# A change to a kernel

A Trainium2 kernel in raw Bass. Each change is traced through the code before it is run; then its result is given, and at the end why.

## The inputs

From the reference program:

~~~python
D_MODEL = 1024
BATCH = 1
SEQ = 256
DEPTH = 2
DEC_BATCH = 8
DEC_SEQ = 8
PAST_LEN = 2048
PAGE_SIZE = 128
N_EVEN = (DEPTH + 1) // 2
N_ODD = DEPTH // 2
RET_HEADS = 4
RET_DK = D_MODEL // 8
RET_DV = D_MODEL // 8
ML_HEADS = 4
ML_DK = D_MODEL // 8
ML_DV = D_MODEL // 8
ML_CONV = 4
HG_HEADS = 8
HG_DK = D_MODEL // 8
HG_DV = D_MODEL // 8
D_FF = 2816
N_EXPERTS = 8
TOP_K = 2
D_FF_EXPERT = 2816
RET_CHUNK = 128
ML_CHUNK = 128
HG_CHUNK = 16
ROPE_BASE = 10000.0
EPS = 1e-6
FORGET_BIAS_LO = 3.0
FORGET_BIAS_HI = 6.0
RET_W = RET_HEADS * RET_DV
ML_W = ML_HEADS * ML_DV
HG_W = HG_HEADS * HG_DV
AB_SPLITS = (RET_HEADS * RET_DK, RET_HEADS * RET_DK, RET_W, RET_W,
             ML_HEADS * ML_DK, ML_HEADS * ML_DK, ML_W, ML_W, ML_HEADS, ML_HEADS)
AB_IN = sum(AB_SPLITS)
C_SPLITS = (HG_HEADS * HG_DK, HG_HEADS * HG_DK, HG_W, HG_W)
C_IN = sum(C_SPLITS)
kernel_name = 'hybrid_retnet_mlstm_hgrn2_moe_step'
~~~

The reference program's inputs, by name, type and shape:

~~~text
x_prompt: float32 [1, 256, 1024]
x_sample: float32 [8, 8, 1024]
state_ret: float32 [1, 8, 4, 128, 128]
state_mlstm_c: float32 [1, 8, 4, 128, 128]
state_mlstm_n: float32 [1, 8, 4, 128]
state_mlstm_m: float32 [1, 8, 4]
state_conv: float32 [1, 8, 3, 1024]
state_hgrn: float32 [1, 8, 8, 128, 128]
ln_mix: float32 [2, 1024]
ln_ffn: float32 [2, 1024]
ln_final: float32 [1024]
w_in_ab: float32 [1, 1024, 4104]
b_gates_ab: float32 [1, 8]
conv_w_ab: float32 [1, 4, 1024]
conv_b_ab: float32 [1, 1024]
ret_gn: float32 [1, 512]
ml_gn: float32 [1, 512]
w_out_ab: float32 [1, 1024, 1024]
w_in_c: float32 [1, 1024, 4096]
hg_lower: float32 [2, 1024]
hg_gn: float32 [1, 1024]
w_out_c: float32 [1, 1024, 1024]
w_ffn_gate: float32 [1, 1024, 2816]
w_ffn_up: float32 [1, 1024, 2816]
w_ffn_down: float32 [1, 2816, 1024]
w_router: float32 [1, 1024, 8]
b_router: float32 [1, 8]
w_moe_gate: float32 [1, 8, 1024, 2816]
w_moe_up: float32 [1, 8, 1024, 2816]
w_moe_down: float32 [1, 8, 2816, 1024]
~~~

## The kernel

This version passes the check below. Parts that the changes do not touch are left out, as marked.

~~~python
import math
from contextlib import ExitStack
import numpy as np
import concourse.bass as bass
from concourse import mybir
F32 = mybir.dt.float32
I32 = mybir.dt.int32
F32R = mybir.dt.float32r
ALU = mybir.AluOpType
ACT = mybir.ActivationFunctionType
AX = mybir.AxisListType
P = 128
D = 1024
KD = D // P
TP = 256
NB, TS = 8, 8
SMP = NB * TS
NT = TP + SMP
BLK = [(0, 128), (128, 128), (256, 64)]
H4 = 4
HG = 8
DH = 128
# ... lines 23 to 38 left out
CHW = [1024, 1024, 768]
NCH = 3
NUNIT = 35
SLOT_OF = [int(s) for s in "01230123012301230123012301230120312"]
# ... lines 43 to 51 left out
AB_STEPS = [(w.rstrip("0123456789"), int("0" + w.lstrip("abcdefghijklmnopqrstuvwxyz_"))) for w in """
    rq x0 x1 x2 x3 x4 x5 x6 x7 carry gates rk rope0 rope1 columns rv score0 score1 mq0 mq1 along weigh0 mq2 along weigh1 conv0 center0 conv1
    silu0 mq3 state0 wh wl wh state1 conv2 wl score2 conv3 silu1 mk0 mk1 silu2 wh silu3 score3 weigh2 mk2
    along weigh3 silu4 wl state2 conv4 mv0 conv5 mk3 state3 conv6 wh silu5 shift4 wh mv1 wl silu6 mv2 mv3
    conv7 center1 silu7 wl mv4 score4 mv5 mo0 weigh4 wh shift5 wl mo1 state4 score5 wh center2 wl mo2
    finish4 weigh5 finish5 center3 center4 conv_out rg0 state5 center5 var0 root0 shift6 score6 mo3 weigh6
    mix0 mix1 wh mix2 gate0 wl rg1 shift7 finish6 score7 mix3 gate1 wh state6 mix4 mix5 wl center6 weigh7
    rg2 finish7 gate2 rg3 center7 gate3 h4 h5 state7 h0 h1 h2 h3
""".split()]
# ... lines 61 to 69 stand in the diff
    xend1 wh g4 lb8 kend1 wh wl g5 turn4 turn5 silug0 out4 sq4 gate0 out5 sq5 wl gate1 state4 varc0 rootc0
    turn6 gate2 gate3 state5 turn7 g6 out6 sq6 silug1 mixc0 mixc1 mixc2 mixc3 h0 h1 h2 h3 out7 sq7 gate4 gate5
    mixc4 mixc5 h4 h5 varc1 rootc1 g7 state6 silug2 gate6 gate7 mixc6 h6 mixc7 h7 wh wl state7
""".split()]
CONST = {}
# ... lines 75 to 91 left out
def constants():
# ... lines 93 to 105 left out
    half = DH // 2
    inv = (10000.0 ** (-(np.arange(half, dtype=np.float32) / np.float32(half)).astype(np.float64))).astype(np.float32)
# ... lines 108 to 111 left out
    scale = DH ** -0.5
# ... lines 113 to 118 left out
    for h, g in enumerate(GAMMA):
        decay[:, h, :TP] = np.where(t >= s, g ** np.maximum(t - s, 0), 0) * scale
        decay[:SMP, h, TP:] = np.where(same, g ** np.maximum(t8 - s8, 0), 0) * scale
        qdec[:, h, :] = (g ** (np.arange(SMP) % TS + 1.0))[None, :] * scale
# ... lines 123 to 153 left out
def trunk_kernel(nc, A, O):
    with ExitStack() as ctx:
# ... lines 156 to 158 left out
        def S(name):
            if name not in sems:
                sems[name] = ctx.enter_context(nc.semaphore(name))
            return sems[name]
# ... lines 163 to 199 left out
        K = region(2560, KD, NT)
        G = region(5120, KD, NT)
        GC = region(18176, KD, NT)
        V = region(7680, 3, D)
# ... lines 204 to 217 left out
        CUM = region(5120, KD, NT)
        LV = [[region(18176 + (2 * s + i) * 4 * NT, 4, NT) for i in range(2)] for s in range(2)]
# ... lines 220 to 247 left out
        WH = [parts(f"w_hi_{i}", at, UNIT) for i, at in enumerate(SLOT_AT)]
        WL = [parts(f"w_lo_{i}", at + UNIT, UNIT) for i, at in enumerate(SLOT_AT)]
# ... lines 250 to 273 left out
        step = -1
# ... lines 275 to 278 left out
        SRC = small[:, 0:24].rearrange("p (c r h) -> p c r h", c=3, r=2)
# ... lines 280 to 282 left out
        LB = small[:, 128:136]
        OMLB = small[:, 136:144]
# ... lines 285 to 292 left out
        TOTAL = sb("TOTAL", [P, HG])
# ... lines 294 to 326 left out
        RTOK = sb("RTOK", [P, 3])
# ... lines 328 to 372 left out
        def after_empty(eng, name):
            kind, n = ticket[name]
            eng.wait_ge(emptied[kind], n + 1)
        L_FIRST, L_SAMPLE, L_SECOND = slice(0, P), slice(P, P + SMP), slice(P + SMP, NT)
# ... lines 377 to 380 left out
        def level_halves(L, X, j):
            m = 1 << j
            a, b = blocks(X[:, :, 0:P], j), blocks(X[:, :, P:TP], j)
            early, late = blocks(L[:, :, L_FIRST], j), blocks(L[:, :, L_SECOND], j)
# ... lines 385 to 389 left out
            else:
                both, out = blocks(X[:, :, P:NT], j), blocks(L[:, :, 0:P + SMP], j)
                firsts.append((out[:, :, :, 0:m], both[:, :, :, 0:m], both[:, :, :, m - 1:m]))
                s, out = blocks(X[:, :, TP:NT], j), blocks(L[:, :, L_SAMPLE], j)
# ... lines 394 to 397 left out
        def _(pe):
            mm = nc.tensor.matmul
            part = {"act": "act", "dve": "dve", "tile": "act"}
            def open_bank(kind, ahead=0):
                kind = part[kind]
                n = count[kind] + ahead
                b = bank_of(kind, n)
                if b.name in user_of:
                    before, m = user_of[b.name]
                    pe.wait_ge(emptied[before], m + 1)
                return b
            def close_bank(kind, ins, name):
                kind = part[kind]
                assert name not in ticket
                n = count[kind]
                ticket[name] = (kind, n)
                user_of[bank_of(kind, n).name] = (kind, n)
                count[kind] += 1
                ins.then_inc(filled[kind], 1)
# ... lines 417 to 420 left out
            def used_unit(key, kind, name):
                unit_read[place[key]] = (filled[ticket[name][0]], ticket[name][1] + 1)
# ... lines 423 to 426 left out
            def tile_parts(w, cols, src, kind, name, ks, ready=None):
                b = open_bank(kind)
                for k in range(ks):
# ... lines 430 to 433 left out
                    if k == ks - 1:
                        close_bank(kind, ins, name)
# ... lines 436 to 448 left out
            def token_tiles(w, src, key, tag):
                for i, (t0, tn) in enumerate(BLK):
                    b = open_bank("dve")
                    for k in range(KD):
                        ins = product3(b[0:tn, 0:256], [x[:, k, t0:t0 + tn] for x in src], [x[:, k, :] for x in w],
                                       k == 0, k == KD - 1)
                    close_bank("dve", ins, (tag, key[2], i))
# ... lines 456 to 468 stand in the diff
                unit_read[place[key]] = (S("half_used"), h + 1)
            def group_tiles(src, c, first):
                for half in range(2):
                    key = ("ab", c, half)
                    w = need_unit(*key)
                    for j in range(4):
                        b = open_bank("act", j if half == 0 else 0)
                        for q in range(4):
                            k = 4 * half + q
# ... lines 478 to 481 left out
                        if half == 1:
                            close_bank("act", ins, ("ab", c, j))
                        elif first and j == 0:
                            first_tiles(range(KD // 2, KD))
                    if half == 0:
                        ins.then_inc(S("half_used"), 1)
                        half_used(key)
                    else:
                        used_unit(key, "act", ("ab", c, 3))
            def group_tokens(src, c, tag):
                for half in range(2):
                    key = ("ab", c, half)
                    w = need_unit(*key)
                    for i, (t0, tn) in enumerate(BLK):
                        b = open_bank("dve", i if half == 0 else 0)
                        for q in range(4):
                            k = 4 * half + q
                            ins = product3(b[0:tn, :], [x[:, k, t0:t0 + tn] for x in src], [x[:, q, :] for x in w],
                                           k == 0, k == KD - 1)
                        if half == 1:
                            close_bank("dve", ins, (tag, i))
                    if half == 0:
                        ins.then_inc(S("half_used"), 1)
                        half_used(key)
                    else:
                        used_unit(key, "dve", (tag, 2))
            SUMMED = {"n1": 0, "n2": KD - 1, "n3": 2 * (KD - 1)}
            def mean_squares(tag):
                b = open_bank("act")
# ... lines 511 to 515 left out
                else:
                    pe.wait_ge(S("squares_summed"), SUMMED[tag] + KD - 1)
                    total = SQF[tag][:, 0, :]
                    if tag == "n2":
# ... lines 520 to 523 left out
                close_bank("act", ins, (tag, "ms"))
            def token_roots(tag):
                pe.wait_ge(S(tag + "_scale"), 1)
                b = open_bank("act")
                for i, (t0, tn) in enumerate(BLK):
                    ins = mm(b[0:tn, i:i + 1], rsq[0:1, t0:t0 + tn], ones[0:1, 0:1], start=True, stop=True)
                close_bank("act", ins, (tag, "rt"))
            def center(u):
# ... lines 532 to 535 left out
                b = open_bank("act")
                ins = mm(b[:, 0:NT], C("center"), OR[:, u, :], start=True, stop=True)
                close_bank("act", ins, ("cen", u))
            def head_variances(tag, g):
                b = open_bank("act")
# ... lines 541 to 547 left out
                close_bank("act", ins, (tag, "var", g))
            def head_scale(tag, u):
                g = 0 if u in HEADS[0] else 1
                pe.wait_ge(S(tag + "_scales"), g + 1)
                b = open_bank("dve" if g == 0 else "act")
# ... lines 553 to 782 left out
            for m in range(KD):
                b = open_bank("dve")
                for half in range(2):
                    w = need_unit("fd", m, half)
                    for q in range(FT // 2):
                        k = FT // 2 * half + q
# ... lines 789 to 792 left out
                    if half == 0:
                        ins.then_inc(S("fd_half_used"), 1)
                        unit_read[place[("fd", m, 0)]] = (S("fd_half_used"), m + 1)
                close_bank("dve", ins, ("fd", m))
                used_unit(("fd", m, 1), "dve", ("fd", m))
            HC = (HH, HL_C)
            def same_scores(s):
                pe.wait_ge(S("hgrn_k"), 4 * s + 4)
# ... lines 801 to 804 left out
                for h in range(4 * s, 4 * s + 4, 2):
                    b = open_bank("dve")
                    for j in range(2):
                        for i in range(2):
                            at = slice(i * P, (i + 1) * P)
                            ins = mm(b[:, (2 * j + i) * P:(2 * j + i + 1) * P], K[:, h + j, at], Q[:, h + j, at],
                                     start=True, stop=True)
                    close_bank("dve", ins, ("diag", h))
                b = open_bank("dve")
                for h in range(4):
                    ins = mm(b[0:SMP, h * SMP:(h + 1) * SMP], K[:, 4 * s + h, TP:NT], Q[:, 4 * s + h, TP:NT],
                             start=True, stop=True)
                close_bank("dve", ins, ("diag", s, "s"))
            def level_scores(s, j):
                L = LV[s][j % 2]
                pe.wait_ge(S(f"level_mul{s}"), 8 - j)
                if j == 7:
                    b = open_bank("dve")
                    for h in range(4):
                        ins = mm(b[:, h * P:(h + 1) * P], L[:, h, L_FIRST], L[:, h, L_SECOND], start=True, stop=True)
                    close_bank("dve", ins, ("lv", s, j))
                    return
                b = open_bank("dve")
                for h in range(4):
                    ins = mm(b[:, h * P:(h + 1) * P], L[:, h, L_FIRST], L[:, h, L_SECOND],
                             start=True, stop=True)
                close_bank("dve", ins, ("lv", s, j, "p") if j < 3 else ("lv", s, j))
                if j < 3:
                    b = open_bank("dve")
                    for h in range(4):
                        ins = mm(b[0:SMP, h * SMP:(h + 1) * SMP], L[:, h, L_SAMPLE], L[:, h, L_SAMPLE], start=True, stop=True)
                    close_bank("dve", ins, ("lv", s, j))
            part.update(tile="tail_dve")
            for n, (name, u) in enumerate(C_STEPS):
                if name in C_GROUP:
# ... lines 840 to 842 left out
                    def tile_done(key=key, name=("c", name, u)):
                        if name[2] % 2:
                            used_unit(key, "dve", name)
# ... lines 846 to 855 left out
                elif name == "ms":
                    mean_squares("n2")
                elif name == "rt":
                    token_roots("n2")
                elif name == "v":
                    key = ("c", 4 + u // 6, u // 3 % 2)
                    token_block(need_unit(*key), HC, key, ("V", 1, u // 6), u % 3)
                elif name in ("la", "lb"):
                    if u == 0:
                        same_scores("ab".index(name[1]))
                    else:
                        level_scores("ab".index(name[1]), 8 - u)
                elif name == "turn":
                    pe.wait_ge(S("hgrn_kend"), u // 4 + 1)
# ... lines 870 to 875 stand in the diff
                    state_prompt(1, u)
                    piece_along(state_samples(1, u))
            projection_out("oc", (HH_O, HL_O), "hn1")
            pe.wait_ge(S("router_in"), 32)
            b = open_bank("dve")
# ... lines 881 to 887 left out
            close_bank("dve", ins, "logit_rows")
            token_roots("n3")
            pe.wait_ge(S("logits_ready"), 1)
            b = open_bank("dve")
            for i, (t0, tn) in enumerate(BLK):
                ins = nc.tensor.transpose(b[0:tn, i * NE:(i + 1) * NE], LGT[:, t0:t0 + tn], ident[0:NE, 0:NE])
            close_bank("dve", ins, "logits")
            for i, (t0, tn) in enumerate(BLK):
                for g in range(2):
                    b = open_bank("act")
                    for k in range(4):
                        ins = nc.tensor.transpose(b[0:tn, k * P:(k + 1) * P], U_R[:, 4 * g + k, t0:t0 + tn], ident)
                    close_bank("act", ins, ("hn", i, g))
            pe.wait_ge(S("chosen"), 1)
            b = open_bank("dve")
            for i, (t0, tn) in enumerate(BLK):
# ... lines 904 to 906 left out
            for i, (t0, tn) in enumerate(BLK):
                ins = mm(b[:, 3 * NE:4 * NE], ones[0:tn, :], SELM[0:tn, i, :], start=(i == 0), stop=(i == 2))
            close_bank("dve", ins, "ranks")
            after_empty(pe, "ranks")
            after_empty(pe, ("hn", 2, 1))
            def spread():
                for g in range(2):
                    for m in range(4):
                        at = slice((4 * g + m) * P, (4 * g + m + 1) * P)
                        ins = nc.tensor.transpose(banks[g][:, m * CAP:(m + 1) * CAP], XS[:, at], ident)
                    ins.then_inc(S("xg_full"), 1)
            def first_block():
                pe.wait_ge(S("first_slots"), 3)
                for g in range(2):
                    for m in range(4):
                        at = slice((4 * g + m) * P, (4 * g + m + 1) * P)
                        for i, (t0, tn) in enumerate(BLK):
# ... lines 924 to 930 left out
            def residual(i):
                t0, tn = BLK[i]
# ... lines 933 to 936 left out
            def expert_round(it, last):
                def gate_or_up(kind, c, q):
# ... lines 939 to 946 left out
                    wh, wl = [w[SLOT_OF[p]][:, 0:unit_size(p)].rearrange("p (k n) -> p k n", n=CHW[c]) for w in (WH, WL)]
                    for j in range(2):
                        k = 2 * q + j
                        for g, at in bank_columns(c):
                            out = banks[(0 if kind == "g" else 2) + g][:, 0:at.stop - at.start]
                            ins = product3(out, (XGH[:, k, :], XGL[:, k, :]), (wh[:, j, at], wl[:, j, at]),
# ... lines 953 to 960 left out
                def down(c, r):
# ... lines 962 to 967 left out
                    wh, wl = [w[SLOT_OF[p]][:, :].rearrange("p (j n) -> p j n", n=D) for w in (WH, WL)]
# ... lines 969 to 1005 left out
        def _(sp):
# ... lines 1007 to 1011 left out
            def load_dense(n):
                if n >= DSTAGE:
                    sp.wait_ge(S("dense_split"), n - DSTAGE + 1)
                key, c, half = plan[n]
# ... lines 1016 to 1025 left out
                elif key == "ab" and c in WIDE:
                    for k in range(4 * half, 4 * half + 4, 2):
                        src = w_ab[:, k:k + 2, c * 512:(c + 1) * 512]
                        sp.dma_start(v[:, k - 4 * half:k - 4 * half + 2, :], src).then_inc(sem, 16)
# ... lines 1030 to 1102 left out
        def _(act):
            tick = {"n": 0}
            act_step = S("act_step")
            def step(ins):
                tick["n"] += 1
                ins.then_inc(act_step, 1)
                return tick["n"]
            def take(name):
                after_fill(act, name)
                kind, n = ticket[name]
                assert kind in ("act", "tail_act")
                held["kind"] = kind
                return bank_of(kind, n)
            held = {"kind": "act"}
            def free(ins):
                ins.then_inc(emptied[held["kind"]], 1)
# ... lines 1119 to 1126 left out
            def split_dense():
# ... lines 1128 to 1133 left out
                fn(unit_flat(n, DWH), unit_flat(n, DST), ACT.Copy).then_inc(S("dense_hi"), 1)
            def high_of(tag, src, k, hi):
                act.wait_ge(S(tag + "_value"), k + 1)
                fn(hi[:, k, :], src[:, k, :], ACT.Copy).then_inc(S(tag + "_hi"), 1)
# ... lines 1138 to 1157 left out
            fn(RS[:, :], RS[:, :], ACT.Sqrt, scale=1.0 / D, bias=C("eps")).then_inc(S("token_roots"), 1)
            free(fn(prm[:, :], take("prm")[:, 0:NPRM], ACT.Copy))
            def first_high(k):
# ... lines 1161 to 1163 left out
                fn(HH[:, k, :], b[:, 0:NT], ACT.Copy, scale=prow("ln_mix", k)).then_inc(S("n0_hi"), 1)
# ... lines 1165 to 1173 left out
            fn(WGH[:, :, 32:GROW], wgate[:, :, H4:2 * H4], ACT.Copy).then_inc(S("wgate_hi"), 1)
# ... lines 1175 to 1191 left out
            def gate_rows():
# ... lines 1193 to 1198 left out
                fn(Z_R, Z_R, ACT.Identity, bias=gbias[:, 1:2]).then_inc(S("gate_rows"), 1)
# ... lines 1200 to 1202 left out
                fn(L_R, L_R, ACT.Ln, bias=1.0).then_inc(S("gate_rows"), 1)
                act.wait_ge(S("gate_exps_in"), 1)
                fn(wprow[0:H4, :], wprow[0:H4, :], ACT.Exp).then_inc(S("gate_exps"), 1)
                fn(WE_R, WE_R, ACT.Exp).then_inc(S("gate_exps"), 1)
# ... lines 1207 to 1242 left out
            def mixed_high(out, src, u):
                hi = {"mix0": HH, "mix1": HH_O}[out]
                fn(hi[:, u, :], src[:, u, :], ACT.Copy).then_inc(S(out + "_hi"), 1)
# ... lines 1246 to 1249 left out
            def shift(u):
# ... lines 1251 to 1258 left out
                fn(WB[0:SMP, 384:448], WB[0:SMP, 384:448], ACT.Exp,
                   bias=SRC[0:SMP, 2, 0, h:h + 1]).then_inc(S("w_exp"), 1)
            for name, u in AB_STEPS:
                if name in ("rq", "rk"):
                    split_dense()
                    for h in range(4):
                        if h == 3 and name == "rk":
                            split_dense()
                        free(fn((Q, K)[GROUP[name]][:, h, :], take(("ab", GROUP[name], h))[:, 0:NT], ACT.Copy))
# ... lines 1268 to 1279 left out
                elif name == "wh":
                    split_dense()
                elif name == "carry":
                    b = take("carry")
                    act.wait_ge(S("history_zero"), 1)
                    fn(CARRY.rearrange("p k n -> p (k n)"), b[:, 0:192], ACT.Copy)
                    free(fn(NS0, b[:, 192:224], ACT.Copy))
# ... lines 1287 to 1309 left out
                elif name == "h":
# ... lines 1311 to 1313 left out
                    else:
                        after_empty(act, ("hn0", "scale", u))
# ... lines 1316 to 1327 left out
            for u in HEADS[1]:
                after_empty(act, ("hn0", "scale", u))
                mixed_high("mix0", OR, u)
            free(fn(NTO[:, :], take("n_out")[0:36, 0:P], ACT.Copy))
# ... lines 1332 to 1335 left out
            fn(LBT[:, 0:2, :], LBT[:, 0:2, :], ACT.Exp).then_inc(S("lb_exp"), 1)
            projected_out("oab", "n1", U_F, HH_F)
            root("n1")
            for f in range(FT + 1):
                if f > 0:
                    after_empty(act, ("fu", f - 1))
                    fn(FTH[:, f - 1, :], SG[:, (f - 1) % NSG, :], ACT.Copy).then_inc(S("ff_hi"), 1)
# ... lines 1343 to 1346 left out
            for k in range(KD):
                split_dense()
                if k < KD - 1:
                    split_dense()
                squares("n2", lambda k: act.wait_ge(S("fd_added"), k + 1), (k,))
# ... lines 1352 to 1363 stand in the diff
                    fn(chunks, chunks, ACT.Exp).then_inc(S(f"level_exp{s}"), 1)
                else:
                    fn(L[:, :, :], L[:, :, :], ACT.Exp).then_inc(S(f"level_exp{s}"), 1)
            for name, u in C_STEPS:
                if name in ("f", "q") and u < 4:
                    after_empty(act, ("c", name, u))
                    if name == "f":
                        fn(K[:, u, :], K[:, u, :], ACT.Sigmoid).then_inc(S("f_sigmoid"), 1)
                    else:
                        fn(Q[:, u, :], Q[:, u, :], ACT.Silu).then_inc(S("q_silu"), 1)
                elif name == "rt":
# ... lines 1375 to 1385 stand in the diff
                elif name == "silu":
                    after_empty(act, ("c", "q", 7))
                    fn(Q[:, 4:8, :], Q[:, 4:8, :], ACT.Silu).then_inc(S("q_silu"), 1)
                elif name == "silug":
                    at = (slice(0, 4), slice(4, 6), slice(6, 8))[u]
                    after_empty(act, ("c", "g", at.stop - 1))
                    fn(GC[:, at, :], GC[:, at, :], ACT.Silu).then_inc(S("g_silu"), 1)
                elif name in ("xa", "xb"):
# ... lines 1394 to 1401 stand in the diff
                        after_fill(act, ("ss", 1, u - 2, 1))
                    keys(1, u, None)
                elif name == "out":
                    free(fn(OH[:, u, :], take(("num", 1, u))[:, 0:NT], ACT.Copy))
                elif name == "sq":
# ... lines 1407 to 1410 left out
                elif name == "h":
                    after_fill(act, ("hn1", "var", 0 if u in HEADS[0] else 1))
                    after_empty(act, ("hn1", "scale", u))
# ... lines 1414 to 1418 left out
            b = take(("n3", "rt"))
            fn(RTOK[:, 0:2], b[:, 0:2], ACT.Copy)
            free(fn(RTOK[0:SMP, 2:3], b[0:SMP, 2:3], ACT.Copy))
            after_empty(act, ("n3", "rt"))
            for i, (t0, tn) in enumerate(BLK):
                for g in range(2):
                    free(fn(HN[0:tn, i, g * 512:(g + 1) * 512], take(("hn", i, g))[0:tn, :], ACT.Copy,
                            scale=RTOK[0:tn, i:i + 1]))
            act.wait_ge(S("router_diff"), 1)
            fn(GATE[:, :, :], GATE[:, :, :], ACT.Exp).then_inc(S("router_exp"), 1)
            def split_high(done, p, k):
# ... lines 1430 to 1432 left out
                fn(WH[SLOT_OF[p]][:, 0:unit_size(p)], STAGE[:, s, 0:unit_size(p)], ACT.Copy).then_inc(S("unit_hi"), 1)
            def tokens_high(k, g, first):
                act.wait_ge(S("xg_full"), k + g + 1)
                hi = XGH[:, 4 * g:4 * g + 4, :].rearrange("p k n -> p (k n)")
                fn(hi, banks[first + g][:, :], ACT.Copy).then_inc(S("xg_high"), 1)
# ... lines 1438 to 1447 left out
            def expert_round(it, last):
# ... lines 1449 to 1457 left out
                def turned(c):
                    act.wait_ge(S("t_full"), it * NCH + c + 1)
                    for g, at in bank_columns(c):
                        ins = fn(ATH[:, AT_AT[c] + at.start:AT_AT[c] + at.stop], banks[6 + g][:, 0:at.stop - at.start], ACT.Copy)
                    ins.then_inc(S("at_hi"), 1)
                for p in range(NU):
# ... lines 1464 to 1470 left out
                    if p == NU - 1 and last:
# ... lines 1472 to 1474 left out
                        fn(YS[:, 0:512], banks[4][:, :], ACT.Copy).then_inc(S("last_rows"), 1)
                    elif p == NU - 1:
                        act.wait_ge(S("unit_used"), it * NU + CREDIT + NU)
                        act.wait_ge(S("rows_written"), it * 16 + 16 * (NZERO + 1))
                        for g in range(2):
                            ins = fn(YS[:, g * 512:(g + 1) * 512], banks[4 + g][:, :], ACT.Copy)
# ... lines 1481 to 1494 left out
            for i, (t0, tn) in enumerate(BLK):
# ... lines 1496 to 1498 left out
                fn(SS[0:tn, i:i + 1], SS[0:tn, i:i + 1], ACT.Sqrt, scale=1.0 / D, bias=C("eps", tn)).then_inc(
# ... lines 1500 to 1504 left out
        def _(dve):
# ... lines 1506 to 1508 left out
            def step(ins):
                tick["n"] += 1
                ins.then_inc(dve_step, 1)
                dve.wait_ge(dve_step, tick["n"])
            def take(name):
                after_fill(dve, name)
                kind, n = ticket[name]
                assert kind in ("dve", "tail_dve") or "scale" in name
                held["kind"] = kind
                return bank_of(kind, n)
            held = {"kind": "dve"}
            def pad_values():
                v.memset(V[SMP:P, 2, :], 0.0)
# ... lines 1522 to 1525 left out
            def free(ins):
                ins.then_inc(emptied[held["kind"]], 1)
            split = iter(range(NDENSE))
            def split_dense():
# ... lines 1530 to 1533 left out
                v.tensor_tensor(unit_flat(n, DWL), unit_flat(n, DST), unit_flat(n, DWH).bitcast(F32),
                                ALU.subtract).then_inc(S("dense_split"), 1)
            def low(tag, k, src, lo, hi=HH):
                dve.wait_ge(S(tag + "_hi"), k + 1)
                v.tensor_tensor(lo[:, k, :], src[:, k, :], hi[:, k, :].bitcast(F32), ALU.subtract).then_inc(
                    S(tag + "_h"), 1)
            def mixed_low(out, src, u, lo, place):
                dve.wait_ge(S(out + "_hi"), place + 1)
                hi = {"mix0": HH, "mix1": HH_O}[out]
                v.tensor_tensor(lo[:, u, :], src[:, u, :], hi[:, u, :].bitcast(F32), ALU.subtract).then_inc(
# ... lines 1544 to 1588 left out
                    free(v.tensor_copy(V[0:tn, i, 512 * c:512 * (c + 1)], take((("V", 0, c), i))[0:tn, :]))
# ... lines 1590 to 1664 left out
            def mlstm_score(u):
# ... lines 1666 to 1681 left out
                v.tensor_tensor(wps, qe, n0.to_broadcast([P, NB, TS]), ALU.mult).then_inc(S("qn"), 1)
# ... lines 1683 to 1716 left out
            for name, u in AB_STEPS:
# ... lines 1718 to 1736 left out
                elif name == "mv":
                    half, i = u // 3, u % 3
                    tn, at = BLK[i][1], 512 + 256 * half
                    free(v.tensor_copy(V[0:tn, i, at:at + 256], take((("V", 0, 1), half, i))[0:tn, 0:256]))
# ... lines 1741 to 1769 left out
                elif name == "gate":
                    after_empty(dve, ("hn0", "scale", u))
# ... lines 1772 to 1802 left out
            v.tensor_tensor(LBT[:, 0, :], bound[:, 0, :], LBT[:, 2, :], ALU.subtract)
            v.tensor_tensor(LBT[:, 1, :], bound[:, 1, :], LBT[:, 2, :], ALU.subtract).then_inc(S("lb_max"), 1)
# ... lines 1805 to 1807 left out
            step(v.tensor_tensor(LB, LBT[:, 1, :], LBT[:, 2, :], ALU.mult))
            step(v.tensor_scalar(OMLB, LB, -1.0, 1.0, ALU.mult, ALU.add))
            dve.wait_ge(S("stores"), 16 * 6)
            projected_out("oab", "n1", 0, U_F, HL_F, HH_F)
            for f in range(FT + 1):
# ... lines 1813 to 1819 left out
                if f > 0:
                    dve.wait_ge(S("ff_hi"), f)
                    v.tensor_tensor(FTL[:, f - 1, :], SG[:, (f - 1) % NSG, :], FTH[:, f - 1, :].bitcast(F32),
                                    ALU.subtract).then_inc(S("ff_ready"), 1)
# ... lines 1824 to 1828 left out
            for k in range(KD):
# ... lines 1830 to 1835 left out
                gained("n2", 8, k, U_C)
                if k > 0:
                    low("n2", k - 1, U_C, HL_C)
                if k > 1:
                    add_squares("n2", k - 1)
                if k < KD - 1:
                    split_dense()
            low("n2", KD - 1, U_C, HL_C)
# ... lines 1844 to 1862 stand in the diff
                for out, c, ref in firsts:
                    ins = v.tensor_tensor(out, ref.to_broadcast(list(c.shape)), c, ALU.subtract)
# ... lines 1865 to 1870 stand in the diff
                    v.tensor_tensor(L[:, :, L_FIRST], L[:, :, L_FIRST], K[:, at, 0:P], ALU.mult).then_inc(S(f"level_mul{s}"), 1)
                    return
                for out, q, _ in level_halves(L, Q[:, at, :], j)[1]:
                    v.tensor_tensor(out, out, q, ALU.mult)
                for out, k, _ in level_halves(L, K[:, at, :], j)[0]:
# ... lines 1876 to 1879 left out
            def level_scores(s, j):
# ... lines 1881 to 1886 left out
                mask = level[:, j, :].bitcast(mybir.dt.uint32).unsqueeze(1).to_broadcast([P, 4, P])
                b = take(("lv", s, j, "p") if j < 3 else ("lv", s, j))
                free(v.copy_predicated(both, mask, b[:, :].rearrange("p (h n) -> p h n", n=P)))
                if j < 3:
                    b = take(("lv", s, j))
                    mask = slevel[:, j, :].bitcast(mybir.dt.uint32).unsqueeze(1).to_broadcast([SMP, 4, SMP])
                    free(v.copy_predicated(PH[0:SMP, 4 * s:4 * s + 4, 384:448], mask,
                                           b[0:SMP, 0:4 * SMP].rearrange("p (h n) -> p h n", n=SMP)))
                if j == 0:
                    below = C("below").bitcast(mybir.dt.uint32).unsqueeze(1).to_broadcast([P, 4, P])
                    after_empty(dve, ("lv", s, 0, "p"))
                    step(v.copy_predicated(PH[:, 4 * s:4 * s + 4, 0:P], below, both))
                    zero = ZERO[:, 0:P].unsqueeze(1).to_broadcast([P, 4, P])
                    v.copy_predicated(both, below, zero).then_inc(S("chunks_parted"), 1)
            def same_scores(s):
                for h in range(4 * s, 4 * s + 4, 2):
                    b = take(("diag", h))
                    for q in range(2):
                        both = PH[:, h + q, 0:384].rearrange("p (i n) -> p i n", n=P)[:, 0:3:2, :]
                        ins = v.tensor_tensor(both, b[:, 2 * q * P:2 * (q + 1) * P].rearrange("p (i n) -> p i n", n=P),
                                              ident.unsqueeze(1).to_broadcast([P, 2, P]), ALU.mult)
                    free(ins)
                b = take(("diag", s, "s"))
                free(v.tensor_tensor(PH[0:SMP, 4 * s:4 * s + 4, 384:448],
                                     b[0:SMP, 0:4 * SMP].rearrange("p (h n) -> p h n", n=SMP),
                                     ident[0:SMP, 0:SMP].unsqueeze(1).to_broadcast([SMP, 4, SMP]), ALU.mult))
            for name, u in C_STEPS:
                if name in C_GROUP:
                    b = take(("c", name, u))
                    if name == "g" and u < 4:
                        after_fill(dve, ("lv", 0, 0))
                    dst = {"f": K, "q": Q, "g": GC}[name]
# ... lines 1919 to 1942 stand in the diff
                    level_products(s, 7 - u)
                elif name in ("da", "db"):
                    s = "ab".index(name[1])
                    if u > 1:
                        after_fill(dve, ("lv", s, 9 - u))
                    level_differences(s, 7 - u)
                elif name in ("la", "lb"):
                    s = "ab".index(name[1])
                    if u == 0:
                        same_scores(s)
                    else:
                        level_scores(s, 8 - u)
                elif name == "end":
# ... lines 1956 to 1966 stand in the diff
                                    ALU.subtract).then_inc(S("end_diff"), 1)
                elif name == "kend":
                    at = slice(4 * u, 4 * u + 4)
                    dve.wait_ge(S("end_exp"), 2 * u + 2)
                    v.tensor_tensor(K[:, at, :], K[:, at, :], LV[u][1][:, :, :], ALU.mult).then_inc(S("hgrn_kend"), 1)
# ... lines 1972 to 2002 left out
            for i in range(3):
                other = LG[:, i, :].unsqueeze(1).to_broadcast([P, NE, NE])
                me = LG[:, i, :].unsqueeze(2).to_broadcast([P, NE, NE])
# ... lines 2006 to 2009 left out
            step(v.tensor_tensor(CM2[:, :, :], CM2[:, :, :], C("tie").unsqueeze(1).to_broadcast([P, 3, 64]), ALU.mult))
# ... lines 2011 to 2013 left out
            v.tensor_tensor(GATE[:, :, :], LG[:, :, :], V1[:, :].unsqueeze(2).to_broadcast([P, 3, NE]),
                            ALU.subtract).then_inc(S("router_diff"), 1)
# ... lines 2016 to 2021 left out
            for i, (t0, tn) in enumerate(BLK):
# ... lines 2023 to 2037 left out
            step(v.tensor_tensor(ROW_OF[:, 1, :], ROW_OF[:, 1, :], ROW_OF[:, 0, :], ALU.subtract))
# ... lines 2039 to 2044 left out
            def split_low(hi, p):
# ... lines 2046 to 2048 left out
                v.tensor_tensor(WL[w][:, 0:n], STAGE[:, s, 0:n], WH[w][:, 0:n].bitcast(F32), ALU.subtract).then_inc(
                    S("unit_split"), 1)
            def tokens_low(k, g, first):
                dve.wait_ge(S("xg_high"), k + g + 1)
                hi, lo = [X[:, 4 * g:4 * g + 4, :].rearrange("p k n -> p (k n)") for X in (XGH, XGL)]
                v.tensor_tensor(lo, banks[first + g][:, :], hi.bitcast(F32), ALU.subtract).then_inc(S("xg_low"), 1)
# ... lines 2055 to 2134 left out
            for i, (t0, tn) in enumerate(BLK):
                dve.wait_ge(S("x_rows"), i + 1)
                dve.wait_ge(S("half_sum"), i + 4)
                for g in range(2):
                    at = slice(g * 512, (g + 1) * 512)
# ... lines 2140 to 2147 left out
        def _(pool):
# ... lines 2149 to 2168 left out
            def spread(layer, u):
                if u >= 1:
                    after_fill(pool, ("ss", layer, u - 1, 1))
                v1 = V[0:SMP, 2, u * DH:(u + 1) * DH].unsqueeze(1).to_broadcast([SMP, NB // 2, DH])
                m = C("hmask", SMP).unsqueeze(2).to_broadcast([SMP, NB // 2, DH])
# ... lines 2174 to 2195 left out
            for name, u in AB_STEPS:
                if name in ("mq", "mk"):
                    conv_tail(4 * (GROUP[name] - 4) + u)
                elif name == "silu" and u >= 4:
                    pool.wait_ge(S("conv_silu"), u + 1)
                    g.tensor_scalar(K[:, u, :], K[:, u, :], DH ** -0.5, None, ALU.mult).then_inc(S("keys_scaled"), 1)
                elif name == "weigh":
                    if u == 0:
                        pool.wait_ge(S("rope_done"), 2)
                        after_empty(pool, (("V", 0, 0), 2))
                    if u >= H4:
                        after_empty(pool, (("V", 0, 1), (u - H4) // 2, 2))
                    spread(0, u)
                elif name == "state":
                    if 1 <= u <= KD - NST:
                        pool.wait_ge(S(f"state_out_{(u - 1) % NST}"), 16 * stored[(u - 1) % NST])
                        load_state(0, u - 1 + NST)
# ... lines 2213 to 2218 stand in the diff
            for name, u in C_STEPS:
                if name == "turn":
                    if u % 2 == 0:
                        after_empty(pool, (("V", 1, u // 4), u % 4 // 2, 2))
                    spread(1, u)
# ... lines 2224 to 2231 left out
            for i, (t0, tn) in enumerate(BLK):
# ... lines 2233 to 2236 left out
            def fetch(j, dst, name):
                for i, (t0, tn) in enumerate(BLK):
# ... lines 2239 to 2263 left out
    ins = {name[3:]: nc.dram_tensor(name, a.shape, F32, kind="ExternalInput").ap() for name, a in arrays.items()}
# ... lines 2265 to 2268 left out
~~~

## The check

Each version is built for the chip and then run in the instruction-level simulator with its race detector on. The run must end, and the outputs must be finite and agree with the reference within bounds. A version can fail by a data race, a semaphore race, a deadlock, NaN or inf, wrong values, a read of memory that it has not written, or a refusal by the build. The simulator fills memory that was never written with NaN and refuses most reads of bytes that still belong to an earlier tile.

## Change 1, to the kernel above

~~~diff
--- before.py
+++ after.py
@@ -61,9 +61,9 @@
 AB_HIGH = [u for name, u in AB_STEPS if name == "h"]
 C_GROUP = {"f": 2, "q": 0, "g": 6}
 C_STEPS = [(w.rstrip("0123456789"), int("0" + w.lstrip("abcdefghijklmnopqrstuvwxyz_"))) for w in """
-    f0 wh wl wh ms f1 forget0 f2 wh f3 ln0 wl forget1 forget2 forget3 q0 q1 wh wl scan0 q2 q3 f4 xa0 da1 f5 xa1
-    pa0 wh wl la0 da2 la1 pa1 xa2 wl da3 pa2 xa3 rt f6 la2 f7 wh pa3 da4 da5 xa4 la3 la4 xa5 pa4 forget4 wl da6
-    q4 forget5 sig1 pa5 forget6 la5 q5 xa6 la6 wh pa6 forget7 ln1 da7 scan1 xa7 q6 q7 wl la7 pa7 silu1 end0
+    f0 wh wl wh ms f1 forget0 f2 wh f3 wl forget1 forget2 forget3 ln0 q0 q1 wh wl scan0 q2 q3 f4 xa0 da1 f5 xa1
+    pa0 wh wl la0 da2 la1 pa1 xa2 wl da3 pa2 xa3 rt f6 la2 f7 wh pa3 da4 da5 xa4 la3 la4 xa5 pa4 wl da6
+    q4 sig1 pa5 forget4 la5 q5 forget5 xa6 la6 wh forget6 forget7 pa6 ln1 da7 scan1 xa7 q6 q7 wl la7 pa7 silu1 end0
     xend0 kend0 v0 xb0 v1 pb0 wh db1 wh xb1 wl lb0 turn0 lb1 v2 la8 v3 db2 pb1 v4 wl wh xb2 wl out0 v5 v6 pb2
     lb2 db3 state0 turn1 v7 xb3 lb3 sq0 v8 wh pb3 out1 wl v9 turn2 db4 out2 sq1 db5 xb4 lb4 state1 v10 state2
     pb4 db6 xb5 g0 lb5 turn3 sq2 xb6 wh v11 pb5 out3 wh wl pb6 sq3 lb6 wl g1 db7 xb7 g2 pb7 g3 lb7 end1 state3
@@ -456,13 +456,14 @@
                 used_unit(key, "dve", (tag, key[2], 2))
             def token_block(w, src, key, tag, i):
                 t0, tn = BLK[i]
-                b = open_bank("dve")
+                kind = "act" if tag[1] == 1 else "dve"
+                b = open_bank(kind)
                 for k in range(KD):
                     ins = product3(b[0:tn, 0:256], [x[:, k, t0:t0 + tn] for x in src], [x[:, k, :] for x in w],
                                    k == 0, k == KD - 1)
-                close_bank("dve", ins, (tag, key[2], i))
+                close_bank(kind, ins, (tag, key[2], i))
                 if i == 2:
-                    used_unit(key, "dve", (tag, key[2], 2))
+                    used_unit(key, kind, (tag, key[2], 2))
             def half_used(key):
                 h = len(halves_used)
                 halves_used.append(key)
@@ -870,6 +871,7 @@
                     turn_keys(1, u)
                 elif name == "out":
                     after_empty(pe, (("V", 1, u // 4), u % 4 // 2, 2))
+                    pe.wait_ge(S("vx1"), 1)
                     piece_along(outputs(1, u, PH[:, u, :], lambda: pe.wait_ge(S("chunks_parted"), u // 4 + 1), Q[:, u, TP:NT]))
                 elif name == "state":
                     after_empty(pe, (("V", 1, u // 4), u % 4 // 2, 2))
@@ -1352,12 +1354,22 @@
                 high_of("n2", U_C, k, HH)
             split_dense()
             root("n2")
+            def forget(h):
+                s, i = h // 4, h % 4
+                act.wait_ge(S("f_sigmoid"), h + 1 if s == 0 else 5)
+                fn(LV[s][1][:, i, :], K[:, h, :], ACT.Identity, scale=OMLB[:, h:h + 1], bias=LB[:, h:h + 1]).then_inc(
+                    S("forget"), 1)
+                act.wait_ge(S("forget"), h + 1)
+                fn(K[:, h, :], LV[s][1][:, i, :], ACT.Identity, scale=-1.0, bias=1.0).then_inc(S("hgrn_k"), 1)
             def level_exps(s, j):
                 act.wait_ge(S(f"level_diff{s}"), 8 - j)
                 L = LV[s][j % 2]
                 if j == 7:
                     fn(L[:, :, L_SECOND], CUM[:, 4 * s:4 * s + 4, P:TP], ACT.Exp)
-                    fn(L[:, :, L_FIRST], L[:, :, L_FIRST], ACT.Exp).then_inc(S(f"level_exp{s}"), 1)
+                    for i in range(4):
+                        cum = CUM[:, 4 * s + i, :]
+                        ins = fn(L[:, i, L_FIRST], cum[:, 0:P], ACT.Exp, scale=-1.0, bias=cum[:, 0:1])
+                    ins.then_inc(S(f"level_exp{s}"), 1)
                 elif j >= 3:
                     w = L[:, 0:1, 0:1]
                     chunks = bass.AP(tensor=w.tensor, offset=w.offset, ap=[list(w.ap[0]), [NT, 4], [L_SECOND.start, 2], [1, P]])
@@ -1375,11 +1387,19 @@
                     b = take(("n2", "rt"))
                     fn(RTOK[:, 0:2], b[:, 0:2], ACT.Copy)
                     free(fn(RTOK[0:SMP, 2:3], b[0:SMP, 2:3], ACT.Copy))
+                elif name == "v":
+                    after_empty(act, ("n2", "rt"))
+                    c, half, i = u // 6, u // 3 % 2, u % 3
+                    tn, at = BLK[i][1], 512 * c + 256 * half
+                    b = take((("V", 1, c), half, i))
+                    free(fn(V[0:tn, i, at:at + 256], b[0:tn, 0:256], ACT.Copy, scale=RTOK[0:tn, i:i + 1]))
                 elif name == "wh":
                     split_dense()
                 elif name == "sig":
                     after_empty(act, ("c", "f", 7))
                     fn(K[:, 4:8, :], K[:, 4:8, :], ACT.Sigmoid).then_inc(S("f_sigmoid"), 1)
+                elif name == "forget":
+                    forget(u)
                 elif name == "ln":
                     act.wait_ge(S("hgrn_k"), 4 * u + 4)
                     fn(LV[u][1][:, :, :], LV[u][1][:, :, :], ACT.Ln).then_inc(S("forget_ln"), 1)
@@ -1394,8 +1414,12 @@
                     level_exps("ab".index(name[1]), 7 - u)
                 elif name == "xend":
                     act.wait_ge(S("end_diff"), u + 1)
-                    at = slice(4 * u, 4 * u + 4)
-                    fn(LV[u][1][:, :, :], LV[u][1][:, :, :], ACT.Exp).then_inc(S("end_exp"), 1)
+                    at, end = slice(4 * u, 4 * u + 4), LV[u][1]
+                    for i in range(4):
+                        cum = CUM[:, 4 * u + i, :]
+                        fn(end[:, i, 0:P], cum[:, 0:P], ACT.Exp, scale=-1.0, bias=TOTAL[:, 4 * u + i:4 * u + i + 1])
+                        fn(end[:, i, P:TP], cum[:, P:TP], ACT.Exp, scale=-1.0, bias=cum[:, TP - 1:TP])
+                    fn(end[:, :, TP:NT], end[:, :, TP:NT], ACT.Exp).then_inc(S("end_exp"), 1)
                     fn(ES[:, at, :], CUM[:, at, TP:NT], ACT.Exp).then_inc(S("end_exp"), 1)
                 elif name == "turn":
                     if u >= 2:
@@ -1844,19 +1868,8 @@
             add_squares("n2", KD - 1)
             split_dense()
             scale_of("n2")
-            def forget(h):
-                s, i = h // 4, h % 4
-                dve.wait_ge(S("f_sigmoid"), h + 1 if s == 0 else 5)
-                v.tensor_scalar(LV[s][1][:, i, :], K[:, h, :], OMLB[:, h:h + 1], LB[:, h:h + 1], ALU.mult,
-                                ALU.add).then_inc(S("forget"), 1)
-                dve.wait_ge(S("forget"), h + 1)
-                v.tensor_scalar(K[:, h, :], LV[s][1][:, i, :], -1.0, 1.0, ALU.mult, ALU.add).then_inc(S("hgrn_k"), 1)
             def level_differences(s, j):
                 L, cum = LV[s][j % 2], CUM[:, 4 * s:4 * s + 4, :]
-                if j == 7:
-                    v.tensor_tensor(L[:, :, L_FIRST], cum[:, :, 0:1].to_broadcast([P, 4, P]), cum[:, :, 0:P],
-                                    ALU.subtract).then_inc(S(f"level_diff{s}"), 1)
-                    return
                 firsts, seconds = level_halves(L, cum, j)
                 for out, c, ref in seconds:
                     v.tensor_tensor(out, c, ref.to_broadcast(list(c.shape)), ALU.subtract)
@@ -1865,6 +1878,7 @@
                 ins.then_inc(S(f"level_diff{s}"), 1)
             def level_products(s, j):
                 L, at = LV[s][j % 2], slice(4 * s, 4 * s + 4)
+                dve.wait_ge(S("hgrn_k"), 4 * s + 4)
                 dve.wait_ge(S(f"level_exp{s}"), 8 - j)
                 if j == 7:
                     v.tensor_tensor(L[:, :, L_SECOND], L[:, :, L_SECOND], Q[:, at, P:TP], ALU.mult)
@@ -1919,24 +1933,16 @@
                     free(v.tensor_tensor(dst[:, u, :], b[:, 0:NT], rsq[:, :], ALU.mult))
                 elif name == "wl":
                     split_dense()
-                elif name == "v":
-                    after_empty(dve, ("n2", "rt"))
-                    c, half, i = u // 6, u // 3 % 2, u % 3
-                    tn, at = BLK[i][1], 512 * c + 256 * half
-                    b = take((("V", 1, c), half, i))
-                    free(v.tensor_scalar(V[0:tn, i, at:at + 256], b[0:tn, 0:256], RTOK[0:tn, i:i + 1], None, ALU.mult))
-                elif name == "forget":
-                    forget(u)
                 elif name == "scan":
-                    if u == 0:
-                        pad_values()
                     dve.wait_ge(S("forget_ln"), u + 1)
                     for h in range(4):
                         cum, ln = CUM[:, 4 * u + h, :], LV[u][1][:, h, :]
                         v.tensor_tensor_scan(cum[:, P:NT], C("reset")[:, P:NT], ln[:, P:NT], 0.0, ALU.mult, ALU.add)
                         ins = v.tensor_tensor_scan(backward(cum), C("reset")[:, 0:P], backward(ln), 0.0, ALU.mult, ALU.add)
-                    step(ins)
-                    level_differences(u, 7)
+                    ins.then_inc(S(f"level_diff{u}"), 1)
+                    dve.wait_ge(S(f"level_diff{u}"), 1)
+                    at = slice(4 * u, 4 * u + 4)
+                    v.tensor_tensor(TOTAL[:, at].unsqueeze(2), CUM[:, at, 0:1], CUM[:, at, TP - 1:TP], ALU.add)
                 elif name in ("pa", "pb"):
                     s = "ab".index(name[1])
                     dve.wait_ge(S("q_silu"), 4 + s)
@@ -1956,11 +1962,6 @@
                     at = slice(4 * u, 4 * u + 4)
                     end = LV[u][1]
                     after_fill(dve, ("lv", u, 1))
-                    step(v.tensor_tensor(TOTAL[:, at].unsqueeze(2), CUM[:, at, 0:1], CUM[:, at, TP - 1:TP], ALU.add))
-                    v.tensor_tensor(end[:, :, 0:P], TOTAL[:, at].unsqueeze(2).to_broadcast([P, 4, P]), CUM[:, at, 0:P],
-                                    ALU.subtract)
-                    v.tensor_tensor(end[:, :, P:TP], CUM[:, at, TP - 1:TP].to_broadcast([P, 4, P]), CUM[:, at, P:TP],
-                                    ALU.subtract)
                     cs = CUM[:, at, TP:NT].rearrange("p h (b t) -> p h b t", t=TS)
                     v.tensor_tensor(end[:, :, TP:NT].rearrange("p h (b t) -> p h b t", t=TS),
                                     cs[:, :, :, TS - 1:TS].to_broadcast([P, 4, NB, TS]), cs,
@@ -2213,6 +2214,7 @@
                     store_state(0, u)
                     stored[u % NST] += 1
             after_fill(pool, ("fd", KD - 1))
+            g.memset(V[SMP:P, 2, :], 0.0)
             for u in range(NST):
                 pool.wait_ge(S(f"state_out_{u}"), 16 * stored[u])
                 load_state(1, u)
~~~

### Trace

1. The hunks, in order.
- C_STEPS: `ln0` moves behind `forget3`; `forget4`..`forget7` move behind `sig1`. `wh` and `wl` keep their counts.
- `token_block`: layer 1 values are opened and closed with kind "act" instead of "dve".
- PE `out`: a new wait on `vx1`.
- ACT: gains `forget`; level 7 exponentials read CUM with a bias.
- ACT: gains step `v`, and `xend` reads CUM and TOTAL.
- DVE: loses `forget`, the level 7 difference, `v`, `pad_values` at scan0 and two end differences. `level_products` gains a wait on `hgrn_k`; `scan` increments `level_diff` and writes TOTAL.
- Pool: zeroes `V[SMP:P, 2, :]` after `fd`.

2. Forget, first trip. ACT traces f0, f1, forget0. Sigmoid f0 follows `after_empty(act, ("c","f",0))` and raises `f_sigmoid` to 1. forget(0) waits for 1, writes `LV[0][1][:,0,:]` and raises `forget` to 1. It waits for 1, then writes K[:,0] and raises `hgrn_k`. Both same-engine read-after-writes carry a completion wait. OMLB and LB were written by DVE with `step`, ahead of the DVE copy that freed f0, so ACT sees them.

3. Forget, middle and last. forget3 makes `hgrn_k` 4, and `ln0`, now behind it, waits for 4. In the old order ACT would have met `ln0` first and waited for itself; the reorder removes that. For s=1, `sig1` waits for the emptying of f7 and raises `f_sigmoid` from 4 to 5. forget4 waits for 5 and stands behind sig1. forget7 gives `hgrn_k` 8 before `ln1`, which waits for 8. No self-deadlock is left.

4. Who on DVE still needs the result of forget? `level_products` reads K; the new `dve.wait_ge(S("hgrn_k"), 4 * s + 4)` covers it. `scan` reads LV after `forget_ln`, later on ACT than all four forgets. `kend` reads K after `end_exp`. PE `same_scores` already waits for `hgrn_k` at 4s+4. DVE f4..f7 write other K rows than forget0..3. The lost DVE order is replaced everywhere printed.

5. Are the ACT operands legal? `Identity` with [P,1] scale and bias in SBUF computes scale*in+bias, which is what the ACTIVATE formula in the Trainium skill's "ScalarE: Activation LUTs" gives. The immediate form has scale -1 and bias 1; `fn(L_R, L_R, ACT.Ln, bias=1.0)` already uses such a bias.

6. scan0's last `tensor_tensor_scan` raises `level_diff0` to 1. No `da0` or `db0` occurs in the steps, so the deleted j == 7 branch has no caller. da1 (j=6) gives 2, and level_exps j=6 waits for 8-6=2. da7 (j=0) gives 8. The counts match. The DVE queue is strict FIFO, and DVE waits for `level_diff` at 1 before TOTAL and the differences read CUM, so the dropped `step(ins)` is replaced.

7. Level 7 exponentials. `xa0` waits for 1, so all scans have read ln from LV[0][1] before ACT overwrites it. The new value is exp(-cum[t] + cum[0]); the old was exp of cum[0]-cum[t]. L_FIRST is 0:128, L_SECOND 192:320, each source 128 wide. The increment sits on the fourth head's last instruction, behind the others in the ACT FIFO. The values are the same apart from rounding.

8. `xend`. For u=0, DVE `end` waits for `("lv",0,1)` filled, so PE has finished reading LV[0][1]. It writes only columns TP:NT and raises `end_diff` to 1. ACT waits for 1 and then writes 0:P and P:TP. Its formulas, TOTAL-cum and cum[TP-1]-cum, equal the deleted differences. TOTAL for head h is column 4u+i, written at scan u as CUM[...,0]+CUM[...,TP-1], before the `end_diff` increment in the same FIFO. `end_exp` still rises twice per u, and `kend` waits for 2u+2. For u=1 the columns are 4..7, `end_diff` is 2 and `end_exp` is 4. Does anything read TOTAL between scan and end? No printed line does.

9. Values on ACT. v0: PE opens an act bank, closes ticket `(("V",1,0),0,0)` of kind act; ACT `take` asserts act or tail_act. c=0, half=0, i=0 gives V[0:128,0,0:256]. v5 gives half 1, i 2, tn 64, columns 256:512. v11 gives c=1, half 1, i 2, columns 768:1024. RTOK is read after `after_empty(act, ("n2","rt"))`, so the same-engine write has completed. The free goes to the emptied counter of the ticket's kind, and waits by `after_empty` in pool and PE look up the ticket's kind, so they follow.

10. Could frees on the act counter fall out of ticket order? `rt`, `v` and `out` are taken by ACT in the step order PE traces. In `C_STEPS`, DVE frees act banks only for "scale" of the second group, after v11. Layer 0 calls keep tag[1] == 0 and so "dve". The body of `piece_along`, which could suspend an open act bank, is left out.

11. Deadlock by cross waits: PE at v_k waits for an earlier act ticket, whose ACT consumer stands earlier in the same step list. ACT at xb_j needs db_j, or scan1 for xb0, earlier in the list. The dependencies named here point backwards. `used_unit` stores the filled counter of the ticket's kind for the weight slot, a real completion of that matmul.

12. The pad. V[64:128,2,:] was zeroed on DVE at scan0; now Pool does it after `fd` 7 is filled. It is SBUF, starts at partition 64, and ACT writes only rows 0:64 of that block, so nothing overlaps. What orders it before PE reads? `pe.wait_ge(S("vx1"), 1)` in `out`, if layer 1's `spread` increments `vx1`; the increment lies in lines left out. `spread(1,0)` stands later on Pool and waits for v2, which PE issues before out0. The "GPSIMD Engine Reference" in the Trainium skill says the cores do not wait for each other between instructions, while completion means all eight are done. Partitions 64..127 belong to cores 4..7. Each core starts the spread instruction only after its own share of the memset, and the spread's completion needs a signal from every core. The wait therefore covers the memset. state0 comes after out0 on PE.

13. What did the V bytes hold at the end of `fd`? V is region 7680..10752. If a buffer that DVE still reads while adding `fd` results lay there, the earlier memset would race. The map of those regions is left out. PE reads up to fd 7 are finished by `after_fill`. Whether `pad_values` did more than the V memset is also not visible.

14. Weighing: every moved producer and consumer on printed lines has its wait, the counts agree, and the step list was reordered to suit ACT's new role. The riskiest new access is the Pool memset of V against PE's read in `out`, closed by the `vx1` wait; its early end rests on the hidden region map. A pass is the forecast, with a data race on V's bytes the next candidate.

Verdict before the run: it passes the check (chance of passing: 77 in 100).

### Result

The version passed the check. It also gave the right result on a Trainium2 chip.

## Why change 1 passed

A near version deadlocked:

~~~text
DeadlockException: Deadlock detected!
simulate(): machine quiescent with 28 timeline(s) still parked — deadlock:
  core 0 I-10968: parked on SemWait { wait: SyncWait { sync_type: semaphore, id: 115, ant_name: Some("emptied_by_tail_act"), wait_mode: sem_ge_imm, wait_value: Some(11), wait_reg: None }, receive_overhead_ns: 35 }
  core 0 I-3687: parked on SemWait { wait: SyncWait { sync_type: semaphore, id: 144, ant_name: Some("hgrn_k"), wait_mode: sem_ge_imm, wait_value: Some(4), wait_reg: None }, receive_overhead_ns: 12 }
[cut]
~~~

From that version to this one:

~~~diff
--- before.py
+++ after.py
@@ -62,7 +62,7 @@
 C_GROUP = {"f": 2, "q": 0, "g": 6}
 C_STEPS = [(w.rstrip("0123456789"), int("0" + w.lstrip("abcdefghijklmnopqrstuvwxyz_"))) for w in """
-    f0 wh wl wh ms f1 forget0 f2 wh f3 ln0 wl forget1 forget2 forget3 q0 q1 wh wl scan0 q2 q3 f4 xa0 da1 f5 xa1
-    pa0 wh wl la0 da2 la1 pa1 xa2 wl da3 pa2 xa3 rt f6 la2 f7 wh pa3 da4 da5 xa4 la3 la4 xa5 pa4 forget4 wl da6
-    q4 forget5 sig1 pa5 forget6 la5 q5 xa6 la6 wh pa6 forget7 ln1 da7 scan1 xa7 q6 q7 wl la7 pa7 silu1 end0
+    f0 wh wl wh ms f1 forget0 f2 wh f3 wl forget1 forget2 forget3 ln0 q0 q1 wh wl scan0 q2 q3 f4 xa0 da1 f5 xa1
+    pa0 wh wl la0 da2 la1 pa1 xa2 wl da3 pa2 xa3 rt f6 la2 f7 wh pa3 da4 da5 xa4 la3 la4 xa5 pa4 wl da6
+    q4 sig1 pa5 forget4 la5 q5 forget5 xa6 la6 wh forget6 forget7 pa6 ln1 da7 scan1 xa7 q6 q7 wl la7 pa7 silu1 end0
     xend0 kend0 v0 xb0 v1 pb0 wh db1 wh xb1 wl lb0 turn0 lb1 v2 la8 v3 db2 pb1 v4 wl wh xb2 wl out0 v5 v6 pb2
     lb2 db3 state0 turn1 v7 xb3 lb3 sq0 v8 wh pb3 out1 wl v9 turn2 db4 out2 sq1 db5 xb4 lb4 state1 v10 state2
~~~

Moving `forget` from DVE to ACT makes ACT both raise `hgrn_k` and wait on it. An engine cannot pass a wait that only its own later instructions can meet. That rule follows from the code: ACT traces `C_STEPS` in order, and a wait in front holds what follows.

`ln` does `act.wait_ge(S("hgrn_k"), 4 * u + 4)`. The near version's list reads `forget0 f2 wh f3 ln0 wl forget1 forget2 forget3`. With forget0 alone done, `hgrn_k` is 1 and `ln0` wants 4, while the other three increments stand behind it. The message shows `I-3687` parked on `hgrn_k` with `wait_value: Some(4)`. It names no engine, and PE and DVE also wait for 4. `I-10968`, parked on `emptied_by_tail_act` at 11, is likely a follower.

The passing list puts `ln0` behind `forget3`. It also puts forget4 and forget5 behind `sig1`. `forget` waits for `f_sigmoid` 5 when s is 1, and only `sig1` on ACT raises it from 4 to 5. The near order would have stuck there too (not run separately). Both lists place forget7 before `ln1`, which wants 8. With the old DVE `forget`, these were waits between two engines, so the old list could work.

The trace in hindsight. The forecast was right, and step 3 decided it: `ln0` behind `forget3`, and forget4 and forget5 behind `sig1`, are the orders that free ACT from waiting for itself. Only the step list differs between the two versions.

Step 1 is inexact in "`forget4`..`forget7` move behind `sig1`": forget6 and forget7 already stood behind `sig1` in the old list and only change place there; forget4 and forget5 are the two that cross it.

Step 12 is false in "Partitions 64..127 belong to cores 4..7": counted from the memset's start partition 64, its 64 rows fall to cores 0..3. Its argument by per-core order and all-core completion does not depend on those numbers.

Step 9's ticket "of kind act" is doubtful: the message's `emptied_by_tail_act` makes tail_act likely, and the lookup by ticket works either way.

Step 12 rested on the left-out increment of `vx1`, step 13 on the left-out region map, and step 10 on the body of `piece_along`. The pass settles these for the simulated run, and the correct chip result agrees.

To carry over. When work moves to another engine, list every semaphore it raises and find that same engine's own waits on them; in the shared step list, each such wait must stand behind all the increments it counts.
